# A change to a kernel

A Trainium2 kernel in raw Bass. Each change is traced through the code before it is run; then its result is given, and at the end why.

## The inputs

From the reference program:

~~~python
D_MODEL = 1024
BATCH = 1
SEQ = 128
DEPTH = 2
DEC_BATCH = 1
DEC_SEQ = 512
PAST_LEN = 256
GRID_W = 64
HEAD_DIM = 64
MIX_WIDTH = D_MODEL
GROUP_WIDTH = MIX_WIDTH // 4
GROUP_HEADS = GROUP_WIDTH // HEAD_DIM
GLA_HEADS = GROUP_HEADS
GLA_LOWRANK = 16
GLA_TAU = 16.0
GLA_CHUNK = 64
SWA_HEADS = GROUP_HEADS
SWA_KV_HEADS = 2
SWA_WINDOW = 128
SWA_BLOCK = 128
NA_HEADS = GROUP_HEADS
NA_KH = 8
NA_KW = 16
GDN_HEADS = GROUP_HEADS
GDN_CONV = 3
GDN_CHUNK = 64
D_FF = 2816
N_EXPERTS = 8
TOP_K = 2
D_FF_EXPERT = 1024
N_DENSE = (DEPTH + 1) // 2
N_MOE = DEPTH // 2
ROPE_BASE = 10000.0
CTX_BLOCK = 128
EPS = 1e-6
NEG_INF = -1e30
SWA_KV_WIDTH = SWA_KV_HEADS * HEAD_DIM
IN_SPLITS = [GROUP_WIDTH] * 4 + [GLA_LOWRANK] * 2 + [GROUP_WIDTH, SWA_KV_WIDTH, SWA_KV_WIDTH] + [GROUP_WIDTH] * 3 + [GROUP_WIDTH] * 4 + [GDN_HEADS] * 4
IN_COLS = sum(IN_SPLITS)
kernel_name = 'hybrid_parallel_heads_diffusion_step'
~~~

The reference program's inputs, by name, type and shape:

~~~text
x_prompt: float32 [1, 128, 1024]
x_sample: float32 [1, 512, 1024]
cache_swa_k: float32 [1, 2, 2, 256, 64]
cache_swa_v: float32 [1, 2, 2, 256, 64]
cache_na_k: float32 [1, 2, 4, 256, 64]
cache_na_v: float32 [1, 2, 4, 256, 64]
state_gla: float32 [1, 2, 2, 4, 64, 64]
state_gdn: float32 [1, 2, 2, 4, 64, 64]
c: float32 [1, 1024]
c_ctx: float32 [1024]
w_mod: float32 [2, 1024, 6144]
b_mod: float32 [2, 6144]
norm1_g: float32 [2, 1024]
norm2_g: float32 [2, 1024]
w_in: float32 [2, 1024, 3376]
w_out: float32 [2, 1024, 1024]
gla_wup: float32 [2, 2, 16, 256]
gla_bup: float32 [2, 2, 256]
gla_onorm: float32 [2, 64]
swa_qnorm: float32 [2, 64]
swa_knorm: float32 [2, 64]
swa_sink: float32 [2, 4]
na_qnorm: float32 [2, 64]
na_knorm: float32 [2, 64]
na_rpb: float32 [2, 4, 15, 31]
gdn_conv: float32 [2, 3, 768]
gdn_alog: float32 [2, 2, 4]
gdn_dtbias: float32 [2, 2, 4]
gdn_onorm: float32 [2, 64]
ffn_w1: float32 [1, 1024, 2816]
ffn_w3: float32 [1, 1024, 2816]
ffn_w2: float32 [1, 2816, 1024]
moe_router: float32 [1, 1024, 8]
moe_w1: float32 [1, 8, 1024, 1024]
moe_w3: float32 [1, 8, 1024, 1024]
moe_w2: float32 [1, 8, 1024, 1024]
~~~

## The kernel

This version passes the check below. Parts that the changes do not touch are left out, as marked.

~~~python
from contextlib import ExitStack
import numpy as np
import concourse.bass as bass
from concourse import mybir
F32 = mybir.dt.float32
BF16 = mybir.dt.bfloat16
F16 = mybir.dt.float16
ALU = mybir.AluOpType
ACT = mybir.ActivationFunctionType
AX = mybir.AxisListType
P = 128
D = 1024
KT = D // P
NP_TOK, NS_TOK = 128, 512
T = NP_TOK + NS_TOK
# ... lines 16 to 18 left out
L = 64
# ... lines 20 to 25 left out
SLOT = KT * WCOL
# ... lines 27 to 31 left out
CAP = 128
# ... lines 33 to 37 left out
AQ, AK, AV, AR, SQ, SK, NQ, NK, DQ, DK, DV, DR, SMALL = 0, 2, 4, 6, 8, 10, 11, 13, 15, 17, 19, 21, 23
NBLK = 24
R_BETA, R_DEC = 32, (64, 96)
C_N1, C_N2, C_BMOD, C_BUP, C_AON, C_SQN, C_SKN, C_SINK, C_NQN, C_NKN, C_CONV, C_ALOG, C_DTB, C_DON, C_EPS, C_ONE, \
    C_ZERO = 0, 8, 16, 64, 68, 69, 70, 71, 75, 76, 77, 95, 96, 97, 98, 99, 100
NPAR = 101
OA, OB, OC, OD = 0, 2, 4, 6
def build(nc, A):
    with ExitStack() as ctx:
        def sb(name, shape, dt=F32):
            return ctx.enter_context(nc.sbuf_tensor(name, shape, dt))
        def sem(name):
            return ctx.enter_context(nc.semaphore(name))
        xT = sb("xT", [P, KT, T])
        hT = sb("hT", [P, KT, T])
        pj = sb("pj", [P, NBLK, T])
        vtok = sb("vtok", [P, 5, V_COLS])
        scan = sb("scan", [P, 8, T])
        ring = sb("ring", [P, NSLOT, SLOT])
# ... lines 57 to 63 left out
        incl = sb("incl", [P, 2, 2, L], BF16)
# ... lines 65 to 80 left out
        before = sb("before", [P, P], BF16)
        tokid = sb("tokid", [P, 5], F16)
        block_expert = sb("block_expert", [P, BLOCKS], mybir.dt.int32)
        ps = ctx.enter_context(nc.psum_tensor("ps", [P, 8 * 512], F32))
# ... lines 85 to 88 left out
        rpb = pj[:, 0:8, :].rearrange("p a b -> p (a b)")[:, 0:4 * 16 * L].rearrange(
# ... lines 90 to 92 left out
        def pair(n):
            return ps[:, (n % 4) * 1024:(n % 4) * 1024 + T]
        def bank(n, w=512):
            return ps[:, n * 512:n * 512 + w]
        def halves(region, n):
            return region.bitcast(F16)[:, 0:n], region.bitcast(F16)[:, n:2 * n]
        def split_slot(phase, n):
            at = (wk[:, 0:SLOT], wk[:, SLOT:2 * SLOT], scr[:, 0:SLOT], scr[:, SLOT:2 * SLOT])
            return halves(at[n % (4 if phase == "ffn" else 2)], SLOT)
        def split_h(phase):
            region = pj[:, 16:24, :].rearrange("p a b -> p (a b)") if phase == "ffn" else scr
# ... lines 104 to 122 left out
        names = """front_sq front_sum front_r decay_ready decay_read decay_in decay_ln blocks_ready ht_ready
# ... lines 124 to 130 left out
            f_free f_exp hid_ready out_stored states_out new_kv cache_in attn_done gdn_cols gdn_cols_in gdn_cols_ex gdn_mm gdn_el gdn_cp""".split()
        S = {n: sem(n) for n in names}
# ... lines 133 to 189 left out
        def split_hi(act, phase, n, shift=0, hshift=0):
            act.wait_ge(w_loaded[n % NSLOT], shift * 16 + 16 * uses(n))
            nc.scalar.mul(split_slot(phase, n)[0], ring[:, n % NSLOT, :], W_SCALE).then_inc(S["w_high"], 1)
            n_hi["act"] += 1
        def split_lo(dve, phase, n, shift=0, hshift=0):
            n_hi["dve"] += 1
            dve.wait_ge(S["w_high"], hshift + n_hi["dve"])
            nc.vector.scalar_tensor_tensor(split_slot(phase, n)[1], ring[:, n % NSLOT, :], W_SCALE,
                                           split_slot(phase, n)[0], ALU.mult, ALU.subtract).then_inc(w_used, 1)
# ... lines 199 to 202 left out
        def split_dve(dve, phase):
            hi, lo = split_h(phase)
            for a in range(0, KT, 4):
                n_h["dve"] += 1
                dve.wait_ge(S["h_high"], n_h["dve"])
                nc.vector.tensor_tensor(lo[:, a:a + 4, :], hT[:, a:a + 4, :], hi[:, a:a + 4, :], ALU.subtract)
# ... lines 209 to 224 left out
        def mod_pe(pe, l):
            pe.wait_ge(S["c_padded"], l + 1)
            for j in range(N_MOD):
                pe.wait_ge(w_loaded[(base_mod[l] + j) % NSLOT], 16 * uses(base_mod[l] + j))
                w = slot3(base_mod[l] + j)
                for k in range(KT):
                    mm = nc.tensor.matmul(ps[0:MROW, 0:WCOL], padded[:, k, PAD - 2 * j:PAD - 2 * j + MROW], w[:, k, :],
# ... lines 232 to 237 left out
            for m in range(2):
                nc.tensor.matmul(ps[:, 512 + MROW * m:512 + MROW * (m + 1)], mrows[:, m * P:(m + 1) * P],
# ... lines 240 to 242 left out
        def mod_dve(dve, l):
# ... lines 244 to 248 left out
            nc.vector.tensor_copy(mrows, ps[0:MROW, 0:WCOL])
            meet("dve", dve)
            meet("dve", dve)
            for m in range(2):
                nc.vector.tensor_tensor(mod[:, m::2, :],
                                        ps[:, 512 + MROW * m:512 + MROW * (m + 1)].rearrange("p (j s) -> p j s", s=2),
                                        par[:, l, C_BMOD + m:C_BMOD + 48:2].unsqueeze(2).to_broadcast([P, N_MOD, 2]),
# ... lines 256 to 259 left out
            for w, c in ((0, C_N1), (1, C_N2)):
                nc.vector.scalar_tensor_tensor(s1[:, w], mod[:, 24 * w + 8:24 * w + 16, :], 1.0,
                                               par[:, l, c:c + 8].unsqueeze(2).to_broadcast([P, 8, 2]),
                                               ALU.add, ALU.mult)
            meet("dve", dve)
        def mod_act(act, l):
            for _ in range(4):
                meet("act", act)
        rstd = wk[:, 2 * SLOT:2 * SLOT + T]
        def norm_dve(dve, call, early):
# ... lines 270 to 276 left out
            for k in range(0, KT + 2, 2):
                if k < KT:
                    nc.vector.tensor_tensor(hT[:, k:k + 2, :], xT[:, k:k + 2, :],
                                            rstd.unsqueeze(1).to_broadcast([P, 2, T]), ALU.mult).then_inc(S["normed_v"], 1)
# ... lines 281 to 338 left out
        def in_evac(who, eng, l):
# ... lines 340 to 349 left out
            for j in range(0 if who == "dve" else 1, N_PROD, 2):
                eng.wait_ge(S["prod_ready"], l * N_PROD + j + 1)
                src = pair(j) if j < NBLK else pair(j)[:, 0:V_COLS]
                dst = pj[:, j, :] if j < NBLK else vtok[:, j - NBLK, :]
                if who == "dve":
                    nc.vector.tensor_scalar(dst, src, 1.0 / W_SCALE, None, ALU.mult).then_inc(S["prod_free_v"], 1)
                else:
                    nc.scalar.mul(dst, src, 1.0 / W_SCALE).then_inc(S["prod_free_a"], 1)
# ... lines 358 to 390 left out
        def front_dve(dve, l):
            nc.vector.memset(hT[:, OA:OA + 2, :], 0.0)
            nc.vector.memset(hT[:, OD:OD + 2, :], 0.0)
            for n, (x, nb) in enumerate(((SQ, 3), (NQ, 4))):
                at = 3 * n * T
                nc.vector.tensor_tensor(wk[:, at:at + nb * T].rearrange("p (b t) -> p b t", b=nb), pj[:, x:x + nb, :],
                                        pj[:, x:x + nb, :], ALU.mult).then_inc(S["front_sq"], 1)
# ... lines 398 to 403 left out
            nc.vector.scalar_tensor_tensor(decay_z, scr[:, 0:4 * T], 2.0, decay_z, ALU.mult,
                                           ALU.subtract).then_inc(S["decay_in"], 1)
            dve.wait_ge(S["front_r"], 2 * l + 1)
            for b in range(3):
                g = par[:, l, C_SQN:C_SQN + 1] if b < 2 else par[:, l, C_SKN:C_SKN + 1]
                x = pj[:, SQ + b, :]
# ... lines 410 to 412 left out
            nc.vector.tensor_tensor(decay_z, scr[:, 0:4 * T], decay_z, ALU.subtract)
# ... lines 414 to 417 left out
            for b in range(4):
                g = par[:, l, C_NQN:C_NQN + 1] if b < 2 else par[:, l, C_NKN:C_NKN + 1]
                x = pj[:, NQ + b, :]
# ... lines 421 to 424 left out
            x = pj[:, SQ:SQ + 3, NP_TOK:T]
            r = wk[:, 0:3 * NS_TOK].rearrange("p (b t) -> p b t", b=3)
            nc.vector.tensor_tensor(r, ps[:, 0:3 * 512].rearrange("p (b t) -> p b t", b=3),
                                    cossin[:, 1, :].unsqueeze(1).to_broadcast([P, 3, NS_TOK]), ALU.mult)
            nc.vector.tensor_tensor(x, x, cossin[:, 0, :].unsqueeze(1).to_broadcast([P, 3, NS_TOK]), ALU.mult)
# ... lines 430 to 432 left out
        def front_pe(pe, l):
            for j in range(4):
                for a, b in PIECES:
                    mm = nc.tensor.matmul(pair(j)[:, a:b], wup[:, l, j, :], pj[0:32, SMALL, a:b], start=True, stop=True)
# ... lines 437 to 449 left out
            for b in range(3):
                mm = nc.tensor.matmul(bank(b), rot[:, :], pj[:, SQ + b, NP_TOK:T], start=True, stop=True)
# ... lines 452 to 481 left out
        spare = pj[:, 0:8, :].rearrange("p a b -> p (a b)")[:, 4 * 16 * L:4 * 16 * L + 2 * 256].rearrange(
# ... lines 483 to 487 left out
        def pd(d, b, j=0):
            o = (4 * d + b) * 512 + P * j
            return ps[:, o:o + P].rearrange("p (g c) -> p g c", g=2)
        def wd(i, d):
            return buf(i)[:, P * d:P * d + P]
        def fd(d, b, j=0, n=1):
            o = (4 * d + b) * 512 + P * j
            return ps[:, o:o + P * n]
# ... lines 496 to 507 left out
        def gla_front_dve(dve, l, s, it, i, ahead):
            for d, t in enumerate(chunks(i, s, ahead)):
                q, k, v = (pj[:, b:b + 2, bass.ds(t, L)] for b in (AQ, AK, AV))
                last = L - 1 if d == 0 else 0
                decay = cols[:, 4 + 2 * d:6 + 2 * d].unsqueeze(2)
# ... lines 513 to 518 left out
                nc.vector.tensor_tensor(w4(A_KE)[:, d], w4(A_KI)[:, d], decay.to_broadcast([P, 2, L]),
# ... lines 520 to 525 left out
        def gla_dve(dve, l, s, it, i, front):
            ts = chunks(i, s)
            for d in range(2):
                dve.wait_ge(S["gla_prod"][d], it + 1)
                nc.vector.tensor_tensor(w4(A_AM)[:, d], pd(d, 0), incl[:, d], ALU.mult)
# ... lines 531 to 535 left out
            for d, t in enumerate(ts):
# ... lines 537 to 539 left out
                nc.vector.tensor_tensor(st, st, cols[:, 2 * d:2 * d + 2].unsqueeze(2).to_broadcast([P, 2, L]), ALU.mult)
# ... lines 541 to 543 left out
        def waited(pe, out):
            nc.tensor.matmul(out, incl[:].rearrange("p d g c -> p (d g c)")[:, 0:P], incl[:, 0, 0, :],
                             start=True, stop=True)
        def corner(d, b):
            o = (4 * d + b) * 512 + 448
            return ps[:, o:o + L]
# ... lines 550 to 571 left out
        def loop_pipelined(eng, l, front, step):
            for s, (_, n) in enumerate(STEPS):
# ... lines 574 to 590 left out
        def scan_out_dve(dve, l, ob, gate, gain):
            meet("dve", dve)
            x = hT[:, ob:ob + 2, :]
            gt = pj[:, gate:gate + 2, :]
# ... lines 595 to 606 left out
        def scan_out_act(act, l, gate):
            meet("act", act)
            sigmoid(act, l, wk[:, 2 * T:4 * T], pj[:, gate:gate + 2, :].rearrange("p b t -> p (b t)")).then_inc(
# ... lines 610 to 613 left out
        CONV_E = ((wk[:, 6 * T:8 * T], pj[:, 5:7, :].rearrange("p b t -> p (b t)")) * 2)[0:3]
        def row(n):
            return pj[:, n, :]
        def conv_dve(dve, l):
            z = row(0)
            nc.vector.tensor_scalar(z, pj[:, SMALL, :], par[:, l, C_DTB:C_DTB + 1], None, ALU.add)
# ... lines 620 to 622 left out
            nc.vector.tensor_tensor(row(1), row(1), z, ALU.subtract).then_inc(S["row_in"], 1)
            def conv(q):
                for b in (2 * q, 2 * q + 1):
                    nc.vector.tensor_scalar(tmp(b), pj[:, DQ + b, :], tap(b, 1), None, ALU.mult)
                dve.drain()
                for b in (2 * q, 2 * q + 1):
                    for a, e in STREAMS:
                        nc.vector.scalar_tensor_tensor(tmp(b)[:, a + 1:e], pj[:, DQ + b, a:e - 1], tap(b, 0),
                                                       tmp(b)[:, a + 1:e], ALU.mult, ALU.add)
                dve.drain()
                for b in (2 * q, 2 * q + 1):
                    for a, e in STREAMS:
                        nc.vector.scalar_tensor_tensor(tmp(b)[:, a:e - 1], pj[:, DQ + b, a + 1:e], tap(b, 2),
# ... lines 636 to 639 left out
            def silu(q):
                dve.wait_ge(S["conv_exp"], 3 * l + q + 1)
                x, y = pj[:, DQ + 2 * q:DQ + 2 * q + 2, :], wk[:, 2 * q * T:(2 * q + 2) * T]
# ... lines 643 to 650 left out
                for j in range(0, 4, 2):
                    nc.vector.tensor_copy(scan[:, 4 - 4 * n + j, :], pair(j)).then_inc(S["spread_free_v"], 1)
            conv(0)
            conv(1)
            dve.wait_ge(S["row_exp"], l + 1)
            nc.vector.scalar_tensor_tensor(z, z, 0.0, row(1), ALU.max, ALU.add)
            dve.drain()
            nc.vector.tensor_scalar(z, z, row(3)[:, 0:1], -1.0, ALU.mult, ALU.mult)
            dve.drain()
            scan_chunks(row(4), z, 0, 64, 96)
            scan_chunks(row(4), z, 1, 96, 128)
            dve.drain().then_inc(S["row_scanned"], 1)
            silu(0)
            spread(0)
            conv(2)
            silu(1)
            spread(1)
            cols_dve(dve, l)
            for q in range(2):
                dve.wait_ge(S["conv_r"], 2 * l + q + 1)
                for b in (2 * q, 2 * q + 1):
                    x = pj[:, DQ + b, :]
                    nc.vector.scalar_tensor_tensor(x, x, L ** -0.5 if q == 0 else 1.0, tmp(b), ALU.mult, ALU.mult)
                if q == 0:
                    silu(2)
            meet("dve", dve)
        def conv_pe(pe, l):
            for n, (r, rows_, src) in enumerate(((R_BETA, 8, row(2)), (None, 4, row(4)))):
                pe.wait_ge(S["row_exp" if n == 0 else "row_scanned"], l + 1)
                if n:
                    pe.wait_ge(S["spread_free_v"], 4 * l + 2)
                    pe.wait_ge(S["spread_free_a"], 4 * l + 2)
                for j in range(4):
                    r0 = R_DEC[j // 2] if r is None else r
                    for a, b in PIECES:
                        mm = nc.tensor.matmul(pair(j)[:, a:b], sel[r0:r0 + rows_, j, :], src[r0:r0 + rows_, a:b],
                                              start=True, stop=True)
                mm.then_inc(S["spread_ready"], 1)
            pe.wait_ge(S["spread_free_v"], 4 * l + 4)
            pe.wait_ge(S["spread_free_a"], 4 * l + 4)
            cols_pe(pe, l)
            for q in range(2):
                if q:
                    pe.wait_ge(S["gdn_cols_in"], l + 1)
                pe.wait_ge(S["conv_sq"], 2 * l + q + 1)
                for b in (2 * q, 2 * q + 1):
                    for p0, p1 in PIECES:
                        mm = nc.tensor.matmul(pair(b)[:, p0:p1], blk[:, :], tmp(b)[:, p0:p1], start=True, stop=True)
                mm.then_inc(S["conv_sum"], 1)
            meet("pe", pe)
        def conv_act(act, l):
            zero, one = par[:, l, C_ZERO:C_ZERO + 1], par[:, l, C_ONE:C_ONE + 1]
            def spread(n):
                act.wait_ge(S["spread_ready"], 2 * l + n + 1)
                for j in range(1, 4, 2):
                    nc.scalar.copy(scan[:, 4 - 4 * n + j, :], pair(j)).then_inc(S["spread_free_a"], 1)
            act.wait_ge(S["row_in"], l + 1)
            nc.scalar.activation(row(1), row(1), ACT.Exp, bias=zero)
            nc.scalar.activation(row(3)[:, 0:1], par[:, l, C_ALOG:C_ALOG + 1], ACT.Exp, bias=zero, scale=1.0)
            sigmoid(act, l, row(2), pj[:, SMALL, :])
            nc.scalar.activation(row(1), row(1), ACT.Ln, bias=one, scale=1.0)
            act.drain().then_inc(S["row_exp"], 1)
            for q in range(3):
                act.wait_ge(S["conv_ready"], 3 * l + q + 1)
                if q == 2:
                    act.wait_ge(S["conv_sq"], 2 * l + 1)
                sigmoid(act, l, CONV_E[q], wk[:, 2 * q * T:(2 * q + 2) * T]).then_inc(S["conv_exp"], 1)
                if q == 1:
                    spread(0)
            spread(1)
            cols_act(act, l)
            for q in range(2):
                act.wait_ge(S["conv_sum"], 2 * l + q + 1)
                for b in (2 * q, 2 * q + 1):
                    nc.scalar.activation(tmp(b), pair(b), ACT.Ln, bias=par[:, l, C_EPS:C_EPS + 1], scale=1.0)
                act.drain()
                r = wk[:, 2 * q * T:(2 * q + 2) * T]
                nc.scalar.activation(r, r, ACT.Exp, bias=zero, scale=-0.5).then_inc(S["conv_r"], 1)
            meet("act", act)
        WAVES = ((0, 0, 0), (1, 2, 8), (1, 4, 6), (1, 6, 4), (1, 8, 2))
# ... lines 731 to 737 stand in the diff
        def interleave(early, late):
            n, at = 0, {}
            for w in range(NW + 1):
                for i in range(8):
                    for wave, names in ((w - 1, late[i]), (w, early[i])):
                        if 0 <= wave < NW:
                            for name in names:
                                n += 1
                                at[wave, name] = n
            return at
        PE_AT = interleave([(x,) for x in EARLY], [(x,) for x in LATE])
        DVE_AT, ACT_AT = interleave(DVE_EARLY, DVE_LATE), interleave(ACT_EARLY, ACT_LATE)
        def gdn_wait(eng, kind, l, w, name):
            at = {"gdn_mm": PE_AT, "gdn_el": DVE_AT, "gdn_cp": ACT_AT}[kind]
            eng.wait_ge(S[kind], l * len(at) + at[w, name])
        pjf = pj[:, 0:8, :].rearrange("p a b -> p (a b)")
        csb = pj[:, 7, 0:80]
        c_gc, c_end, c_last, c_beta, c_egc, c_kec, c_gl, c_egb = (pj[:, 7, 80 + 40 * j:120 + 40 * j] for j in range(8))
# ... lines 756 to 768 stand in the diff
            return x[:, 256 * d:256 * d + 256].rearrange("p (g c) -> p g c", g=2)
        def gdir4(x, d):
            return x[:, 256 * d:256 * d + 256].rearrange("p (g n c) -> p g n c", g=2, n=2)
        def gtok(w, d):
            a = WAVES[w][1 + d]
            return slice(a * L, a * L + 2 * L)
        def gchunk(w, d, m):
            a = WAVES[w][1 + d] + m
            return slice(a * L, a * L + L)
        def gcols(c, w, d):
            a = WAVES[w][1 + d]
            return c.rearrange("p (a e) -> p e a", e=4)[:, 2 * d:2 * d + 2, a:a + 2].unsqueeze(3).to_broadcast([P, 2, 2, L])
        def gcol(c, w, d, g, m):
            j = 4 * (WAVES[w][1 + d] + m) + 2 * d + g
            return c[:, j:j + 1]
        def gunits():
            for d in range(2):
                for g in range(2):
                    for m in range(2):
                        for p in range(2):
                            yield d, g, m, 4 * d + 2 * g + m, slice(64 * p, 64 * p + 64)
        def alternate(x, v, which):
            return x.rearrange("p (n two s) -> p n two s", two=2, s=2 ** v)[:, :, which, :]
        def blocks_of(x, v):
            return x.rearrange("p (n s) -> p n s", s=2 ** v)
        def cols_pe(pe, l):
            for a in range(10):
                at = slice(a * L, a * L + L)
                for p in range(2):
                    out = ps[64 * p:64 * p + 64, 7 * 512 + 128 + 8 * a:7 * 512 + 136 + 8 * a]
                    decays = ident[64:P, 64:P].rearrange("p (d x) -> p d x", d=2)[:, :, p:p + 3:2]
                    nc.tensor.matmul(out[:, 0:4].rearrange("p (d g) -> p d g", d=2), row(4)[64:P, at], decays,
                                     start=True, stop=True)
                    mm = nc.tensor.matmul(out[:, 4:8], row(2)[:, at], ident[:, R_BETA + p:R_BETA + p + 7:2],
                                          start=True, stop=True)
            mm.then_inc(S["gdn_cols"], 1)
        def cols_dve(dve, l):
            tt = nc.vector.tensor_tensor
            dve.wait_ge(S["gdn_cols"], l + 1)
            nc.vector.tensor_copy(csb, ps[:, 7 * 512 + 128:7 * 512 + 208])
            tt(eye, incl[:, 0, 0], incl[:, 1, 0], ALU.mult)
            dve.wait_ge(S["spread_free_a"], 4 * l + 4)
            last = c_last.rearrange("p (a e) -> p e a", e=4)
            nc.vector.tensor_copy(last[:, 0:2], scan[:, 0:2, L - 1::L])
            nc.vector.tensor_copy(last[:, 2:4], scan[:, 2:4, 0::L])
            dve.drain()
            cs = csb.rearrange("p (a e) -> p a e", e=8)
            nc.vector.tensor_copy(c_gc.rearrange("p (a e) -> p a e", e=4), cs[:, :, 0:4])
            nc.vector.tensor_copy(c_beta.rearrange("p (a e) -> p a e", e=4), cs[:, :, 4:8])
            tt(c_end.rearrange("p (a e) -> p a e", e=4), c_last.rearrange("p (a e) -> p a e", e=4), cs[:, :, 0:4], ALU.subtract)
            dve.drain().then_inc(S["gdn_cols_in"], 1)
        def cols_act(act, l):
            act.wait_ge(S["gdn_cols_in"], l + 1)
            nc.scalar.activation(pj[:, 7, 240:360], pj[:, 7, 80:200], ACT.Exp,
                                 bias=par[:, l, C_ZERO:C_ZERO + 1]).then_inc(S["gdn_cols_ex"], 1)
        def cols_end_dve(dve, l):
# ... lines 825 to 851 stand in the diff
                    if v < 5:
                        nc.tensor.matmul(blocks_of(gbank(w, 1)[h, c], v), xt, alternate(us, v, d), start=True, stop=True)
                    c = slice(256 + 32 * u, 256 + 32 * u + 32)
                    mm = nc.tensor.matmul(blocks_of(gbank(w, 1)[h, c], v), us, alternate(xt, v, 1 - d),
                                          start=True, stop=True)
            elif x == "W":
                gdn_wait(pe, "gdn_el", l, w, "x5")
                for d, g, m, u, h in gunits():
                    c = 2 * L * (u % 4)
                    mm = nc.tensor.matmul(gbank(w, 2 + d)[h, c:c + 2 * L], gunit(w, G_XT, u)[h],
                                          gbuf(w, G_KB, 1024)[h, 2 * L * u:2 * L * u + 2 * L], start=True, stop=True)
            elif x == "NQ":
# ... lines 864 to 871 stand in the diff
                    gdn_wait(pe, "gdn_cp", l, w, "nm")
                    gdn_wait(pe, "gdn_el", l, w, "qn")
                    if w:
                        gdn_wait(pe, "gdn_el", l, w - 1, "s1")
                else:
                    gdn_wait(pe, "gdn_el", l, w, "s0")
                s = WAVES[w][0]
                for d, g, m, u, h in gunits():
                    if m != (n if d == 0 else 1 - n):
                        continue
# ... lines 882 to 890 stand in the diff
            x = (LATE if late else EARLY)[i]
            if x == "P":
                if w >= 2:
                    gdn_wait(act, "gdn_mm", l, w - 2, "C1")
                for d in range(2):
                    for g in range(2):
                        for m in range(2):
                            nc.scalar.activation(gunit(w, G_E, 4 * d + 2 * g + m), scan[:, 2 * d + g, gchunk(w, d, m)],
                                                 ACT.Relu, bias=gcol(c_gc, w, d, g, m), scale=-1.0)
                for d in range(2):
                    nc.scalar.activation(gdir(gbuf(w, G_QD), d), scan[:, 2 * d:2 * d + 2, gtok(w, d)], ACT.Exp, bias=zero)
                act.drain()
                nc.scalar.activation(gbuf(w, G_E), gbuf(w, G_E), ACT.Exp, bias=zero, scale=-1.0).then_inc(S["gdn_cp"], 1)
            elif x[0] == "U" and x != "U0":
                gdn_wait(act, "gdn_mm", l, w, x)
                nc.scalar.copy(gbuf(w, G_US), gbank(w, 0)).then_inc(S["gdn_cp"], 1)
            elif x == "W":
                gdn_wait(act, "gdn_mm", l, w, "W")
# ... lines 909 to 915 stand in the diff
                      gbuf(w, G_AT).rearrange("p (d u c) -> p d u c", d=2, u=4),
                      lvl[:, v, :, 0, :].unsqueeze(2).to_broadcast([P, 2, 4, L]), ALU.mult)
        def gdn_dve(dve, l, w, i, late):
            tt = nc.vector.tensor_tensor
            x = (LATE if late else EARLY)[i]
            ident8 = eye.unsqueeze(1).to_broadcast([P, 8, L])
            def g8(n):
                return gbuf(w, n).rearrange("p (u c) -> p u c", u=8)
            if x == "P":
                gdn_wait(dve, "gdn_cp", l, w, "ex")
                for d in range(2):
# ... lines 927 to 935 stand in the diff
            elif x == "U0":
                gdn_wait(dve, "gdn_mm", l, w, "U0")
                tt(g8(G_X), ident8, gbank(w, 0).rearrange("p (u c) -> p u c", u=8), ALU.subtract).then_inc(S["gdn_el"], 1)
            elif x[0] == "U":
                v = int(x[1])
                if v == 1:
# ... lines 942 to 954 stand in the diff
                        ins = tt(kb[:, d, 1], gdir4(gbank(w, 2), d), gcols(c_egb, w, d), ALU.mult)
# ... lines 956 to 966 stand in the diff
            elif x[0] == "X":
                v = int(x[1])
                gdn_wait(dve, "gdn_mm", l, w, x)
                for d in range(2):
                    half = slice(256 * d, 256 * d + 256)
                    if v < 5:
                        y = alternate(gbuf(w, G_X)[:, half], v, d)
                        tt(y, y, blocks_of(gbank(w, 1)[:, 128 * d:128 * d + 128], v), ALU.subtract)
                    y = alternate(gbuf(w, G_XT)[:, half], v, 1 - d)
# ... lines 976 to 983 stand in the diff
                dve.drain()
                s = WAVES[w][0]
                for d in range(2):
                    m = n if d == 0 else 1 - n
                    for g in range(2):
                        st, c = st_d[s][:, d, g], L * (2 * d + g)
                        nc.vector.scalar_tensor_tensor(st, st, gcol(c_gl, w, d, g, m), gbank(w, 2)[:, c:c + L],
                                                       ALU.mult, ALU.add)
                    o = hT[:, OD:OD + 2, gchunk(w, d, m)]
                    ins = tt(o, o, gbank(w, 3)[:, 2 * L * d:2 * L * d + 2 * L].rearrange("p (g c) -> p g c", g=2), ALU.add)
                ins.then_inc(S["gdn_el"], 1)
        def gdn_all_pe(pe, l):
            for w in range(NW + 1):
                for i in range(8):
                    if w > 0:
                        gdn_pe(pe, l, w - 1, LATE[i])
                    if w < NW:
                        gdn_pe(pe, l, w, EARLY[i])
        def gdn_all_act(act, l):
            for w in range(NW + 1):
                for i in range(8):
                    if w > 0:
                        gdn_act(act, l, w - 1, i, True)
                    if w < NW:
                        gdn_act(act, l, w, i, False)
        def gdn_all_dve(dve, l):
            cols_end_dve(dve, l)
            dve.drain()
            for w in range(NW + 1):
                for i in range(8):
                    if w > 0:
                        gdn_dve(dve, l, w - 1, i, True)
                    if w < NW:
                        gdn_dve(dve, l, w, i, False)
        def attn_units():
            for t in range(5):
                for kind in "BC":
                    for h in range(4):
                        if kind == "B":
                            p, q, k, o, c, vc = h // 2, SQ + h % 2, SK, OB + h % 2, 0, L * (h // 2)
                            loc = [0] if t == 0 else list(range(max(1, t - 1), min(4, t + 1) + 1))
                        else:
                            p, q, k, o, c, vc = h % 2, NQ + h // 2, NK + h // 2, OC + h // 2, 1 + h // 2, P + L * h
                            loc = [0] if t == 0 else [1, 2, 3, 4]
                        yield dict(t=t, kind=kind, h=h, hs=slice(64 * p, 64 * p + 64), q=q, k=k, o=o, c=c, vc=vc,
                                   loc=loc, ctx=0 if t == 0 else 2, nl=P * len(loc), n=P * len(loc) + (PAST if t else 0))
        UN = list(attn_units())
        NU = len(UN)
        def lbuf(u):
            return wk[:, (u % 3) * 800:(u % 3) * 800 + 800]
        def ptbuf(u):
            return wk[:, 2400 + (u % 2) * 768:2400 + (u % 2) * 768 + 768]
        def attn_scores(pe, u, base):
            x = UN[u]
            if u >= 2:
                pe.wait_ge(S["lg_ready"], base + u - 1)
            q = pj[x["hs"], x["q"], x["t"] * P:(x["t"] + 1) * P]
            b = 2 * (u % 2)
            mm = nc.tensor.matmul(bank(b)[:, 0:x["nl"]], q,
                                  pj[x["hs"], x["k"], x["loc"][0] * P:(x["loc"][-1] + 1) * P], start=True, stop=True)
            if x["ctx"]:
                mm = nc.tensor.matmul(bank(b + 1)[:, 0:PAST], q, ck[x["hs"], x["c"], :], start=True, stop=True)
            mm.then_inc(S["sc_ready"], 1)
        def attn_pv(pe, u, base):
            x = UN[u]
            pe.wait_ge(S["pt_copied"], base + u + 1)
            if u >= 2:
                pe.wait_ge(S["pv_free"], base + u - 1)
            vs = [vtok[:, t, x["vc"]:x["vc"] + L] for t in x["loc"]] + [cv[:, j, x["vc"]:x["vc"] + L]
                                                                       for j in range(x["ctx"])]
            for j, v in enumerate(vs):
                mm = nc.tensor.matmul(bank(6 + u % 2)[x["hs"], 0:P], v, ptbuf(u)[:, j * P:(j + 1) * P],
                                      start=(j == 0), stop=(j == len(vs) - 1))
            mm.then_inc(S["pv_ready"], 1)
        def attn_pe(pe, l):
            base = l * NU
            pe.wait_ge(S["cache_in"], 80 * (l + 1))
            attn_scores(pe, 0, base)
            attn_scores(pe, 1, base)
            for u in range(NU):
# ... lines 1064 to 1068 left out
                for j in range(UN[u]["n"] // P):
                    mm = nc.tensor.transpose(ps[:, 4 * 512 + j * P:4 * 512 + (j + 1) * P],
# ... lines 1071 to 1076 left out
        def attn_dve(dve, l):
# ... lines 1078 to 1080 left out
            nc.vector.tensor_tensor(r3, r3, nmask[:, 0, :].unsqueeze(1).to_broadcast([P, 64, L]), ALU.mult)
            dve.drain()
            nc.vector.tensor_tensor(r3, r3, nmask[:, 1, :].unsqueeze(1).to_broadcast([P, 64, L]), ALU.add)
            dve.drain()
            def logits(u):
# ... lines 1086 to 1092 left out
                elif x["kind"] == "B":
# ... lines 1094 to 1127 left out
        def attn_act(act, l):
# ... lines 1129 to 1134 left out
            for u in range(NU + 1):
# ... lines 1136 to 1141 left out
                if u > 0:
# ... lines 1143 to 1147 left out
                    nc.scalar.copy(ptbuf(v)[:, 0:n], ps[:, 4 * 512:4 * 512 + n]).then_inc(S["pt_copied"], 1)
# ... lines 1149 to 1173 left out
        def residual(d, src, g):
            for s, (a, b) in enumerate(STREAMS):
                ins = nc.vector.scalar_tensor_tensor(xT[:, d, a:b], src[:, a:b], mod[:, g + d, s:s + 1],
                                                     xT[:, d, a:b], ALU.mult, ALU.add)
            return ins
# ... lines 1179 to 1187 left out
        flat = pj[:, :, :].rearrange("p a b -> p (a b)")
# ... lines 1189 to 1216 left out
        def msplit(n):
            at = (wk[:, 0:SLOT], wk[:, SLOT:2 * SLOT], scr[:, 0:SLOT], scr[:, SLOT:2 * SLOT], flat[:, 0:SLOT],
                  flat[:, 12288:12288 + SLOT])
            return halves(at[n % NRING], SLOT)
# ... lines 1221 to 1229 left out
        def router_pe(pe):
            for t in range(5):
                for k in range(KT):
                    mm = nc.tensor.matmul(ps[:, t * NE:(t + 1) * NE], hT[:, k, t * P:(t + 1) * P], rt[:, k, :],
                                          start=(k == 0), stop=(k == KT - 1))
            mm.then_inc(S["rt_logits"], 1)
            for g in range(10):
                if g == 7:
                    pe.wait_ge(S["rt_chosen"], 1)
                    for t in range(6):
                        for u in range(min(t + 1, 5)):
                            mm = nc.tensor.matmul(ps[:, t * NE:(t + 1) * NE], before32 if u == t else ones[:, :],
# ... lines 1242 to 1261 left out
        def router_dve(dve):
            tt, ts = nc.vector.tensor_tensor, nc.vector.tensor_scalar
            one = ones[:, 0:1].to_broadcast([P, CAP])
# ... lines 1265 to 1267 left out
            nc.vector.tensor_copy(wk[:, 0:5 * NE], ps[:, 0:5 * NE])
            dve.drain()
            nc.vector.tensor_reduce(att[:, 0:5], lg3, AX.X, ALU.max)
            for t in range(5):
                le = lg3[:, t].unsqueeze(2).to_broadcast([P, NE, NE])
                lf = lg3[:, t].unsqueeze(1).to_broadcast([P, NE, NE])
                tt(cmp[:, t], lf, le, ALU.is_gt)
                tt(ceq[:, t], lf, le, ALU.is_equal)
            dve.drain()
            tt(lg3, lg3, att[:, 0:5].unsqueeze(2).to_broadcast([P, 5, NE]), ALU.subtract).then_inc(S["rt_shift"], 1)
            for t in range(5):
                tt(ceq[:, t], ceq[:, t], tri[:, :, :], ALU.mult)
            dve.drain()
            tt(wk[:, 256:576], wk[:, 256:576], wk[:, 640:960], ALU.add)
# ... lines 1282 to 1290 left out
            count = ps[:, 5 * NE:6 * NE]
            ts(blocks, count, 0.5, None, ALU.is_gt)
            for j in range(1, -(-T // CAP)):
                ts(t0, count, CAP * j + 0.5, None, ALU.is_gt)
                dve.drain()
                tt(blocks, blocks, t0, ALU.add)
                dve.drain()
            c = cmp[:, 0]
            tt(c, blocks.unsqueeze(1).to_broadcast([P, NE, NE]), tri[:, :, :], ALU.mult)
# ... lines 1300 to 1302 left out
            tt(end, base, blocks, ALU.add)
            dve.drain()
            tt(cb, end.unsqueeze(1).to_broadcast([P, BLOCKS, NE]),
               count_up[:, 0:BLOCKS].unsqueeze(2).to_broadcast([P, BLOCKS, NE]), ALU.is_le)
# ... lines 1307 to 1313 left out
            for t in range(5):
                nc.vector.scalar_tensor_tensor(at_e[:, t * NE:(t + 1) * NE], base, float(CAP), ps[:, t * NE:(t + 1) * NE],
                                               ALU.mult, ALU.add)
            dve.drain()
            for c in range(2):
                tt(picked[c], nth[c], at_e, ALU.mult)
# ... lines 1320 to 1328 left out
            tt(wk[:, 64:64 + 5 * NE], wk[:, 64:64 + 5 * NE], chosen, ALU.mult)
            dve.drain()
            nc.vector.tensor_reduce(att[:, 5:10], ge3, AX.X, ALU.add)
            for c in range(2):
                tt(picked[2 + c], nth[c], wk[:, 64:64 + 5 * NE], ALU.mult)
# ... lines 1334 to 1338 left out
            for c in range(2):
                tt(gates[:, 5 * c:5 * c + 5], gates[:, 5 * c:5 * c + 5], att[:, 5:10], ALU.mult)
            dve.drain().then_inc(S["slots_ready"], 1)
        def onehot_dve(dve, b):
            if b >= 1:
                dve.wait_ge(S["tab_mm"], b)
            for j in range(10):
                ins = nc.vector.tensor_scalar(onehot[:, j, :], count_up, float(CAP * b), slot_f[:, j:j + 1], ALU.add, ALU.is_equal)
            ins.then_inc(S["oh_ready"], 1)
# ... lines 1348 to 1371 left out
        def x_dve(dve, b):
            for g in range(2):
                dve.wait_ge(S["xg_high"], 2 * b + g + 1)
                at = slice(4 * g, 4 * g + 4)
                nc.vector.tensor_tensor(xg[1][:, at, :].rearrange("p k s -> p (k s)"), bank(2 + g),
                                        xg[0][:, at, :].rearrange("p k s -> p (k s)"), ALU.subtract).then_inc(S["xg_low"], 1)
# ... lines 1378 to 1390 left out
        def extra_act(act, b):
# ... lines 1392 to 1395 left out
            if b > 10:
                s, half = (b - 11) // 2, (b - 11) % 2
                for j in range(4):
                    ins = nc.scalar.activation(diag[:, j, :], ident[:, :], ACT.Identity, bias=par[:, 1, C_ZERO:C_ZERO + 1],
                                               scale=mod[:, 40 + 4 * half + j, s:s + 1])
                ins.then_inc(S["diag_ready"], 1)
# ... lines 1402 to 1413 left out
        def moe_split_act(act, n):
# ... lines 1415 to 1417 left out
            nc.scalar.mul(msplit(n)[0], mring(n), W_SCALE).then_inc(S["m_high"], 1)
        def moe_split_dve(dve, n):
            dve.wait_ge(S["m_high"], n + 1)
            nc.vector.scalar_tensor_tensor(msplit(n)[1], mring(n), W_SCALE, msplit(n)[0], ALU.mult,
                                           ALU.subtract).then_inc(S["m_used"], 1)
# ... lines 1423 to 1530 left out
        def hid_dve(dve, q):
            dve.wait_ge(S["hd_high"], q + 1)
            hi, lo = (x.rearrange("p c s -> p (c s)") for x in hid_buf(q))
            nc.vector.tensor_tensor(lo, bank(6 + q % 2)[:, 0:256], hi, ALU.subtract).then_inc(S["hd_low"], 1)
# ... lines 1535 to 1564 left out
        def act_buf(i):
            return w3k(halves(pj[:, 8 + 2 * (i % 2):10 + 2 * (i % 2), :].rearrange("p a b -> p (a b)"), 2 * T), 2)
# ... lines 1567 to 1593 left out
        def up_act(act, item, q0):
            for c in range(2):
# ... lines 1596 to 1599 left out
                sigmoid(act, 0, pj[:, 12 + c, :], pair(q), 1.0 / W_SCALE).then_inc(S["f_exp"], 1)
        def up_dve(dve, item, q0):
            hi, lo = act_buf(item)
            for c in range(2):
                e = pj[:, 12 + c, :]
# ... lines 1605 to 1615 left out
                nc.vector.tensor_tensor(lo[:, c, :], e, hi[:, c, :], ALU.subtract).then_inc(S["hid_ready"], 1)
# ... lines 1617 to 1659 left out
        def moe_sp(sp):
# ... lines 1661 to 1666 left out
            for n, x in enumerate(MSEQ):
# ... lines 1668 to 1674 left out
                elif n == NSLOT:
# ... lines 1676 to 1683 left out
        def _(sp):
# ... lines 1685 to 1695 left out
            consts = [(ident, "ident"), (ones, "ones"), (blk, "blk"), (rot, "rot"), (sel, "sel"),
                      (cmask, "cmask"), (incl, "incl"), (lvl, "lvl"), (swamask, "swamask"), (nmask, "nmask"),
# ... lines 1698 to 1725 left out
        def _(pool):
            for l in range(DEPTH):
# ... lines 1728 to 1737 left out
                pool.dma_start(A["new_k"][l], pj[:, SK, 0:NP_TOK]).then_inc(S["states_out"], 16)
                pool.dma_start(A["new_nk"][l], pj[:, NK:NK + 2, 0:NP_TOK]).then_inc(S["states_out"], 16)
# ... lines 1740 to 1745 left out
        def _(pe):
# ... lines 1747 to 1770 left out
        def _(act):
# ... lines 1772 to 1799 left out
        def _(dve):
# ... lines 1801 to 1844 left out
def constants():
# ... lines 1846 to 1869 left out
    c["incl"] = np.broadcast_to(inc[:, :, None, :], (P, 2, 2, L))
# ... lines 1871 to 1956 left out
BITS = ("cmask", "incl", "lvl", "tri", "before")
# ... lines 1958 to 1982 left out
~~~

## The check

Each version is built for the chip and then run in the instruction-level simulator with its race detector on. The run must end, and the outputs must be finite and agree with the reference within bounds. A version can fail by a data race, a semaphore race, a deadlock, NaN or inf, wrong values, a read of memory that it has not written, or a refusal by the build. The simulator fills memory that was never written with NaN and refuses most reads of bytes that still belong to an earlier tile.

## Change 1, to the kernel above

~~~diff
--- before.py
+++ after.py
@@ -731,7 +731,7 @@
         NW = len(WAVES)
         EARLY = ("P", "U0", "U1", "X1", "U2", "X2", "U3", "X3")
         LATE = ("U4", "X4", "U5", "X5", "W", "NQ", "C0", "C1")
-        DVE_EARLY = (("lv0", "lv1"), ("x0",), ("qk",), ("x1",), ("kb",), ("x2",), ("ke",), ("x3",))
+        DVE_EARLY = (("lv0", "qk", "lv1"), ("x0",), (), ("x1",), ("kb",), ("x2",), ("ke",), ("x3",))
         DVE_LATE = (("lv5",), ("x4",), ("qd",), ("x5",), (), ("qn",), ("s0",), ("s1",))
         ACT_EARLY = (("ex",), (), ("us1",), (), ("us2",), (), ("us3",), ())
         ACT_LATE = (("us4",), (), ("us5",), (), ("wk",), ("nm",), (), ())
@@ -756,13 +756,19 @@
         eye = pj[:, 7, 400:400 + L]
         wave_b = [work[:, :, :].rearrange("p a b -> p (a b)"), hT[:, OB:OB + 4, :].rearrange("p a b -> p (a b)")]
         wave_a = ring[:, :, :].rearrange("p a b -> p (a b)")
-        (G_E, G_QD, G_AT, G_LV0, G_LV1, G_X, G_XT, G_US, G_W, _, G_KB, _, G_QK, G_KE, G_N) = range(15)
+        (G_E, G_QD, G_AT, G_LV0, G_LV1, G_X, G_XT, G_US, G_W, _, G_KB, _, G_KQ, _, G_N) = range(15)
         def gbuf(w, n, size=512):
             if w % 2 == 0:
                 return wave_a[:, 512 * n:512 * n + size]
             return wave_b[0][:, 512 * n:512 * n + size] if n < 10 else wave_b[1][:, 512 * (n - 10):512 * (n - 10) + size]
         def gunit(w, n, u):
             return gbuf(w, n)[:, L * u:L * u + L]
+        def gke(w, u):
+            return gbuf(w, G_KQ, 1024)[:, 2 * L * u:2 * L * u + L]
+        def gqk(w, u):
+            return gbuf(w, G_KQ, 1024)[:, 2 * L * u + L:2 * L * u + 2 * L]
+        def gpairs(w, n):
+            return ps[:, 4 * (w % 2) * 512:(4 * (w % 2) + 2) * 512].rearrange("p (u k c) -> p u k c", k=2, c=L)[:, :, n]
         def gbank(w, n):
             return bank(4 * (w % 2) + n)
         def gdir(x, d):
@@ -825,27 +831,26 @@
             dve.wait_ge(S["gdn_cols_ex"], l + 1)
             nc.vector.tensor_tensor(c_egb, c_egc, c_beta, ALU.mult)
         def gdn_pe(pe, l, w, x):
-            K, Q, V = ((lambda h, g, at, r=r: pj[h, r + g, at]) for r in (DK, DQ, DV))
+            K, V = ((lambda h, g, at, r=r: pj[h, r + g, at]) for r in (DK, DV))
             if x == "P":
                 if w >= 2:
                     gdn_wait(pe, "gdn_el", l, w - 2, "s1")
                 for d, g, m, u, h in gunits():
                     at, c = gchunk(w, d, m), slice(L * u, L * u + L)
-                    nc.tensor.matmul(gbank(w, 0)[h, c], K(h, g, at), K(h, g, at), start=True, stop=True)
-                    nc.tensor.matmul(gbank(w, 1)[h, c], K(h, g, at), Q(h, g, at), start=True, stop=True)
+                    qk = 2 * L * (u % 4)
+                    nc.tensor.matmul(gbank(w, d)[h, qk:qk + 2 * L].rearrange("p (k c) -> p k c", k=2), K(h, g, at),
+                                     pj[h, DQ + g:DK + g + 1:2, at], start=True, stop=True)
                     nc.tensor.matmul(gbank(w, 2)[h, c], K(h, g, at), ident[h, h], start=True, stop=True)
                     mm = nc.tensor.matmul(gbank(w, 3)[h, c], V(h, g, at), ident[h, h], start=True, stop=True)
             elif x[0] == "U":
                 v = int(x[1])
-                gdn_wait(pe, "gdn_el", l, w, "lv0" if v == 0 else f"x{v - 1}")
+                gdn_wait(pe, "gdn_el", l, w, "qk" if v == 0 else f"x{v - 1}")
                 for d, g, m, u, h in gunits():
                     mm = nc.tensor.matmul(gbank(w, 0)[h, L * u:L * u + L], gunit(w, (G_LV0, G_LV1)[v % 2], u)[h],
                                           ident[h, h] if v == 0 else gunit(w, G_X, u)[h], start=True, stop=True)
             elif x[0] == "X":
                 v = int(x[1])
                 gdn_wait(pe, "gdn_cp", l, w, f"us{v}")
-                if v == 1:
-                    gdn_wait(pe, "gdn_el", l, w, "qk")
                 for d, g, m, u, h in gunits():
                     us, xt = gunit(w, G_US, u)[h], gunit(w, G_XT, u)[h]
                     c = slice(32 * u, 32 * u + 32)
@@ -864,8 +869,9 @@
                 gdn_wait(pe, "gdn_cp", l, w, "wk")
                 for d, g, m, u, h in gunits():
                     wk_ = gbuf(w, G_W, 1024)[h, 2 * L * u + L:2 * L * u + 2 * L]
-                    nc.tensor.matmul(gbank(w, 0)[h, L * u:L * u + L], wk_, gunit(w, G_KE, u)[h], start=True, stop=True)
-                    mm = nc.tensor.matmul(gbank(w, 1)[h, L * u:L * u + L], wk_, gunit(w, G_QK, u)[h], start=True, stop=True)
+                    qk = 2 * L * (u % 4)
+                    mm = nc.tensor.matmul(gbank(w, d)[h, qk:qk + 2 * L], wk_,
+                                          gbuf(w, G_KQ, 1024)[h, 2 * L * u:2 * L * u + 2 * L], start=True, stop=True)
             else:
                 n = int(x[1])
                 if n == 0:
@@ -882,9 +888,9 @@
                     c = slice(L * (2 * d + g), L * (2 * d + g) + L)
                     st, wv_ = st_d[s][h, d, g], gbuf(w, G_W, 1024)[h, 2 * L * u:2 * L * u + L]
                     nc.tensor.matmul(gbank(w, 2)[h, c], gunit(w, G_N, u)[h], st, start=True, stop=False)
-                    nc.tensor.matmul(gbank(w, 2)[h, c], gunit(w, G_KE, u)[h], wv_, start=False, stop=True)
+                    nc.tensor.matmul(gbank(w, 2)[h, c], gke(w, u)[h], wv_, start=False, stop=True)
                     nc.tensor.matmul(gbank(w, 3)[h, c], st, gunit(w, G_QD, u)[h], start=True, stop=False)
-                    mm = nc.tensor.matmul(gbank(w, 3)[h, c], wv_, gunit(w, G_QK, u)[h], start=False, stop=True)
+                    mm = nc.tensor.matmul(gbank(w, 3)[h, c], wv_, gqk(w, u)[h], start=False, stop=True)
             mm.then_inc(S["gdn_mm"], 1)
         def gdn_act(act, l, w, i, late):
             zero = par[:, l, C_ZERO:C_ZERO + 1]
@@ -909,7 +915,7 @@
                 nc.scalar.copy(gbuf(w, G_W, 1024), ps[:, (4 * (w % 2) + 2) * 512:(4 * (w % 2) + 4) * 512]).then_inc(S["gdn_cp"], 1)
             elif x == "NQ":
                 gdn_wait(act, "gdn_mm", l, w, "NQ")
-                nc.scalar.mul(gbuf(w, G_N), gbank(w, 0), -1.0).then_inc(S["gdn_cp"], 1)
+                nc.scalar.mul(gbuf(w, G_N).rearrange("p (u c) -> p u c", u=8), gpairs(w, 0), -1.0).then_inc(S["gdn_cp"], 1)
         def level(w, v):
             tt = nc.vector.tensor_tensor
             return tt(gbuf(w, (G_LV0, G_LV1)[v % 2]).rearrange("p (d u c) -> p d u c", d=2, u=4),
@@ -927,9 +933,14 @@
                     tt(gdir(gbuf(w, G_AT), d), scan[:, 4 + 2 * d:6 + 2 * d, gtok(w, d)], gdir(gbuf(w, G_E), d), ALU.mult)
                 dve.drain()
                 gdn_wait(dve, "gdn_mm", l, w, "P")
-                tt(gbuf(w, G_AT), gbank(w, 0), gbuf(w, G_AT), ALU.mult)
+                tt(g8(G_AT), gpairs(w, 1), g8(G_AT), ALU.mult)
                 dve.drain()
                 level(w, 0).then_inc(S["gdn_el"], 1)
+                e4 = gbuf(w, G_E).rearrange("p (d u c) -> p d u c", d=2, u=4)
+                tt(e4, e4, incl[:, :, 0, :].unsqueeze(2).to_broadcast([P, 2, 4, L]), ALU.mult)
+                dve.drain()
+                tt(gbuf(w, G_KQ, 1024).rearrange("p (u k c) -> p u k c", k=2, c=L)[:, :, 1], gpairs(w, 0), g8(G_E),
+                   ALU.mult).then_inc(S["gdn_el"], 1)
                 level(w, 1)
                 dve.drain()
                 tt(g8(G_XT), ident8, g8(G_LV0), ALU.subtract).then_inc(S["gdn_el"], 1)
@@ -942,13 +953,7 @@
                     gdn_wait(dve, "gdn_el", l, w, "lv1")
                 if v < 5:
                     ins = level(w, v + 1)
-                if v == 1:
-                    tt(gbuf(w, G_QK).rearrange("p (d u c) -> p d u c", d=2, u=4),
-                       gbank(w, 1).rearrange("p (d u c) -> p d u c", d=2, u=4),
-                       incl[:, :, 0, :].unsqueeze(2).to_broadcast([P, 2, 4, L]), ALU.mult)
-                    dve.drain()
-                    tt(gbuf(w, G_QK), gbuf(w, G_QK), gbuf(w, G_E), ALU.mult).then_inc(S["gdn_el"], 1)
-                elif v == 2:
+                if v == 2:
                     kb = gbuf(w, G_KB, 1024).rearrange("p (d g n k c) -> p d k g n c", d=2, g=2, n=2, k=2)
                     for d in range(2):
                         tt(kb[:, d, 0], gdir4(gbank(w, 3), d), gcols(c_beta, w, d), ALU.mult)
@@ -956,11 +961,12 @@
                     ins.then_inc(S["gdn_el"], 1)
                 elif v == 3:
                     for d in range(2):
-                        ins = tt(gdir4(gbuf(w, G_KE), d), gdir4(gbank(w, 2), d), gcols(c_kec, w, d), ALU.mult)
+                        ke = gbuf(w, G_KQ, 1024).rearrange("p (d g n k c) -> p d k g n c", d=2, g=2, n=2, k=2)
+                        ins = tt(ke[:, d, 0], gdir4(gbank(w, 2), d), gcols(c_kec, w, d), ALU.mult)
                     ins.then_inc(S["gdn_el"], 1)
                 elif v == 4:
                     ins.then_inc(S["gdn_el"], 1)
-                else:
+                elif v == 5:
                     for d in range(2):
                         ins = tt(gdir(gbuf(w, G_QD), d), gdir(gbuf(w, G_QD), d), pj[:, DQ:DQ + 2, gtok(w, d)], ALU.mult)
                     ins.then_inc(S["gdn_el"], 1)
@@ -976,8 +982,8 @@
                     ins = tt(y, y, blocks_of(gbank(w, 1)[:, 256 + 128 * d:384 + 128 * d], v), ALU.subtract)
                 ins.then_inc(S["gdn_el"], 1)
             elif x == "NQ":
-                gdn_wait(dve, "gdn_mm", l, w, "NQ")
-                tt(gbuf(w, G_QD), gbuf(w, G_QD), gbank(w, 1), ALU.subtract).then_inc(S["gdn_el"], 1)
+                gdn_wait(dve, "gdn_cp", l, w, "nm")
+                tt(g8(G_QD), g8(G_QD), gpairs(w, 1), ALU.subtract).then_inc(S["gdn_el"], 1)
             elif x[0] == "C":
                 n = int(x[1])
                 gdn_wait(dve, "gdn_mm", l, w, x)
~~~

### Trace

1. The hunks, in order.
- `DVE_EARLY`: name "qk" moves from slot 2 to slot 0, between "lv0" and "lv1"; slot 2 becomes empty. Semaphore `gdn_el` numbering.
- Buffers: `G_QK` (12) and `G_KE` (13) become one 1024-column `G_KQ`; helpers `gke`, `gqk`, `gpairs` are new.
- PE "P": the K·K and K·Q matmuls merge, into banks 0 and 1 by d. U0 waits "qk"; X1 loses its "qk" wait.
- PE "NQ": two matmuls merge, into banks 0 and 1. C0/C1 use `gke`/`gqk`.
- ACT "NQ": reads `gpairs(w, 0)`.
- DVE "P": AT reads `gpairs(w, 1)`; `G_E` is masked in place; QK is formed here.
- DVE U1 loses its QK block; U3 writes ke interleaved; `else` becomes `elif v == 5`.
- DVE "NQ": waits `gdn_cp` "nm" instead of `gdn_mm` "NQ".

2. Numbering of `gdn_el`. Do the increments still come in the listed order? DVE "P" increments on `level(w, 0)`, then on the KQ product, then on the `G_XT` subtract: lv0, qk, lv1. U0 gives x0. U1 now runs `level(w, 2)` and falls through every branch, so there is no increment, matching `()`. X1 gives x1, U2 kb, X2 x2, U3 ke, X3 x3. That is nine early names and nine early increments, as before. The late ones, with v==4 for lv5 and v==5 for qd, are untouched. The wave 0 values are lv0=1, qk=2, lv1=3, x0=4, and they agree.

3. PE "P" operands. `pj[h, DQ + g:DK + g + 1:2, at]` with DQ=15, DK=17: g=0 gives slice 15:18:2, blocks 15 and 17; g=1 gives 16:19:2, blocks 16 and 18. So k=0 is Q and k=1 is K. The moving operand is [64, 2, 64], and the output is `qk:qk + 2 * L`, 128 columns viewed [64, 2, 64]. Offset `2 * L * (u % 4)` peaks at 384, so it ends at 512, inside one bank. The stationary operand is K(h,g,at), so slot 0 is K_i·Q_j and slot 1 is K_i·K_j, the same orientation as the removed pair. Start partitions h are 0 or 64 on both operands.

4. Does `gpairs` match? It takes 1024 columns from bank 4(w%2), split u=8, k=2, c=64. Unit u starts at 128u; u=4..7 start at 512, bank d=1, offset 128(u%4). This is exact. `gpairs(w, 1)` is KK for AT and `gpairs(w, 0)` is KQ for QK. `g8(G_AT)` is [P, 8, 64] at 64u, the order the units use (4d+2g+m), so shapes agree. Each tensor_tensor has only one PSUM operand.

5. Could PE overwrite banks 0 or 1 while DVE still reads KQ? U0 writes bank 0 in wave w. Its wait is now `"qk" if v == 0`, and qk is incremented by the instruction that reads both banks; the AT read is earlier and drained. X1 writes bank 1 after U0 in PE order, so the dropped "qk" wait is covered. Between P(w) and U0(w) PE issues only late[1] of w-1, in the other four banks. ACT's first touch of bank 0 is us1, after U1. No collision appears.

6. `G_E` masked in place. Who else reads it? ACT writes it in "P" and DVE waits "ex". AT's multiply reads it, followed by `dve.drain()`. Then `tt(e4, e4, incl...)`, a drain, and the QK product. No other printed reader remains. The mask is [P,2,L] widened to [P,2,4,L], the same operand the old block used. E is exp of minus a Relu, so it is at most 1 and finite; KQ·(E·incl) equals the former (KQ·incl)·E. The next ACT write, for w+2, waits "C1" of w, which follows qk through PE.

7. `G_KQ` storage. Index 12 with 1024 columns spans 6144..7168 in the ring for even waves. For odd waves it is 1024..2048 in `wave_b[1]`, which holds 4·640=2560 columns. `G_N` starts at 7168, or at 2048..2560, without overlap. `G_KB` is 10 and 11. Slot 1 is written at "P", earlier than before. Has C1 of w-2 finished reading it? ACT's "P" waits `"C1"` of w-2 before "ex", and DVE waits "ex"; also DVE's own C1 step for w-2 sits one outer trip earlier. The old contents are free.

8. ke layout. `"p (d g n k c) -> p d k g n c"`, indexed `[:, d, 0]`, gives [P, g, n, c] at column 128(4d+2g+n)+0, matching `gke`'s `2 * L * u`. `gqk` adds L, matching `[:, :, 1]` in "P". NQ reads all 128 columns per unit: slot 0 gives wk·KE, slot 1 wk·QK. ACT takes `gpairs(w, 0)` for N, DVE takes `gpairs(w, 1)` for QD. Neither is swapped. Both halves are written before NQ: qk early, ke before x3, and NQ follows W, which waits "x5".

9. NQ's PSUM. Banks 0 and 1 are overwritten by NQ: their last readers are us5 (ACT, before "wk") and x5 (DVE, awaited by W). Both are ordered. Now ACT and DVE both read both banks. Could they collide? DVE waits `gdn_cp` "nm", which ACT's multiply raises on completion, so qn starts after it. "nm" implies NQ finished. PE's next write to these banks is P of w+2, after "s1". C0 writes banks 2 and 3.

10. Does the new wait close a cycle? DVE late[5] of w-1 needs ACT nm. ACT before that has us2 of w at early[4], needing U2, needing x1 at DVE early[3], already issued. PE before NQ has U2 of w, the same condition. At the last trip, w=NW, no early steps run. No cycle.

11. The removed U1 block also held a `dve.drain()`. What depended on it? `level(w, 2)` writes `G_LV0`; `G_XT`'s read of it finished under the retained "lv1" wait, and PE's U0 read under DVE's "U0" wait. PE's U2 reads it after "x1". That increment is on a later DVE instruction; the Trainium skill's TensorE page gives DVE as strict FIFO, and its VectorE page has each op's start held until the 8-stage pipe empties, with held starts excepted. Besides, a `gdn_mm` "X1" wait stands between, and `level(w, 3)` and `level(w, 4)` are published the same way through x2 and x3. X1's in-place update of `G_X` needs x0: PE's U1 waited x0 and DVE waits "X1". `G_XT` was awaited at "lv1". `level(w, 3)` rewrites `G_LV1` after X1, so after PE's U1.

12. Start flags. Merged matmuls are all `start=True, stop=True` in banks 0 and 1, so clearing a bank's bits loses no accumulation. The accumulating C groups stay in banks 2 and 3 with unchanged flags.

13. Leftover names: `Q` was used only in "P"; no printed line still uses `G_QK` or `G_KE`.

14. Weighing. Layout, numbering, orientation and bank ownership all agree. The riskiest new access is DVE's QK read of banks 0 and 1 against U0's write, closed by U0's wait on "qk"; next is the shared NQ read, closed by the "nm" wait. What remains is slight doubt over level 2's publication through x1. The forecast is a pass.

Verdict before the run: it passes the check (chance of passing: 90 in 100).

### Result

The version passed the check.

## Why change 1 passed

A near version failed with a data race:

~~~text
RaceCondition: Single-core race (core 0)
WRITE(ring) without proper synchronization with prior op READ(ring) which is PE instruction #2328, but this WRITE is only synchronized with PE instructions through #2327.
Prior Instruction I-4488 :  PE Matmult wait:S[gdn_el]>=5 out=[dt.float32@ps_set:[[4096, 64], [1, 64]]] in=[dt.float32@ring_set+2560:[[8192, 64], [1, 64]], dt.float32@ring_set+1536:[[8192, 64], [1, 64]]] start_tensor_calc=True stop_tensor_calc=True tile_size=(64, 64) tile_position=(0, 0) 
[cut]
~~~

From that version to this one:

~~~diff
--- before.py
+++ after.py
@@ -967,5 +967,5 @@
                 elif v == 4:
                     ins.then_inc(S["gdn_el"], 1)
-                else:
+                elif v == 5:
                     for d in range(2):
                         ins = tt(gdir(gbuf(w, G_QD), d), gdir(gbuf(w, G_QD), d), pj[:, DQ:DQ + 2, gtok(w, d)], ALU.mult)
@@ -983,5 +983,5 @@
                 ins.then_inc(S["gdn_el"], 1)
             elif x == "NQ":
-                gdn_wait(dve, "gdn_mm", l, w, "NQ")
+                gdn_wait(dve, "gdn_cp", l, w, "nm")
                 tt(g8(G_QD), g8(G_QD), gpairs(w, 1), ALU.subtract).then_inc(S["gdn_el"], 1)
             elif x[0] == "C":
~~~

The easiest place to break was U1 on DVE. With the `if v == 1:` QK block gone, v = 1 meets none of `if v == 2`, 3 or 4, so the last branch decides. `elif v == 5:` lets U1 fall through without an increment, as the empty third entry of `DVE_EARLY` promises.

The near version had `else:` there. U1 then multiplied `G_QD` by Q and raised `gdn_el` once more. In wave 0 the counts are lv0 1, qk 2, lv1 3, x0 4, x1 5, so U1's stray increment delivered 5 before DVE's X1 ran. PE's U2 waits on "x1": the message's reader has `wait:S[gdn_el]>=5` and reads ring+2560, which is `G_X` (5·512), and ring+1536, `G_LV0` (3·512). The writer is cut; likely it is X1's in-place subtract on `G_X`, ordered behind PE only through #2327, while the reader is #2328.

The other differing line, DVE's "nm" wait, keeps its read of banks 0 and 1 behind ACT's. The PSUM page gives ScalarE and VectorE reads of one bank and quadrant as a collision. That line alone was not run.

The deciding rule comes from the code: increments must follow the order the name lists number.

On a chip. No chip run of this version is shown, and a pass in the simulator leaves that open.

The trace in hindsight. The forecast was right. Step 2 decided it: U1 "falls through every branch, so there is no increment", with nine early names and nine increments, which recounts correctly. Step 9 closed the second risk with "nm".

Step 11 is false where it says "with held starts excepted": the VectorE page says the op that is not held starts earlier, and a held one waits for every earlier instruction.

The pass settles, for the simulator, the closing doubt about publishing level 2 through x1. Step 14 ranked the QK read as riskiest; the near version's run points to the U1 count of step 2. Step 13 speaks for printed lines only.

To carry over. When a branch is removed from an if/elif chain whose last arm is `else`, check which case now falls into that arm, and recount the semaphore increments against the list that numbers the waits.
